# Last FFN post-norm given four scratch halves instead of two, and the following pre-norm's square sums moved from the vector engine to the tensor engine

A Trainium2 kernel in raw Bass, reviewed for correctness before it was run.

## The reference

~~~python
import jax, jax.numpy as jnp
from jax import lax
import numpy as np
D_MODEL = 1024
BATCH = 1
SEQ = 512
DEPTH = 1
MIX_WIDTH = D_MODEL
CONV_WIDTH = MIX_WIDTH // 2
CONV_GROUPS = 8
CONV_K = 3
MLSTM_HEADS = 4
MLSTM_V_DIM = (MIX_WIDTH - CONV_WIDTH) // MLSTM_HEADS
MLSTM_QK_DIM = MLSTM_V_DIM // 2
CHUNK = 128
D_FF = 2816
FFN_RESIDUAL_SCALE = 0.5
EPS = 1e-6
NEG_INF = -1e30
IN_SIZES = (CONV_WIDTH, CONV_WIDTH, CONV_WIDTH,
            MLSTM_HEADS * MLSTM_QK_DIM, MLSTM_HEADS * MLSTM_QK_DIM,
            MLSTM_HEADS * MLSTM_V_DIM, MLSTM_HEADS * MLSTM_V_DIM,
            2 * MLSTM_HEADS, 2 * MLSTM_HEADS)
W_IN_COLS = sum(IN_SIZES)
def rmsnorm(x, g):
    x32 = x.astype(jnp.float32)
    y = x32 * lax.rsqrt(jnp.mean(x32 * x32, axis=-1, keepdims=True) + EPS)
    return (y * g.astype(jnp.float32)).astype(x.dtype)
def swiglu(x, w_in, w_out):
    gate, up = jnp.split(x @ w_in, 2, axis=-1)
    return (jax.nn.silu(gate) * up) @ w_out
def mlstm_chunkwise(q, k, v, li, lf):
    B, H, S, DK = q.shape
    DV = v.shape[-1]
    NC = S // CHUNK
    q = q.reshape(B, H, NC, CHUNK, DK)
    k = k.reshape(B, H, NC, CHUNK, DK)
    v = v.reshape(B, H, NC, CHUNK, DV)
    li = li.reshape(B, H, NC, CHUNK)
    lf = lf.reshape(B, H, NC, CHUNK)
    b = jnp.cumsum(lf, axis=-1)
    g = b[..., -1]
    causal = jnp.tril(jnp.ones((CHUNK, CHUNK), dtype=bool))
    D = jnp.where(causal, b[..., :, None] - b[..., None, :] + li[..., None, :], NEG_INF)
    m_intra = jnp.max(D, axis=-1)
    w = g[..., None] - b + li
    m_chunk = jnp.max(w, axis=-1)
    e = jnp.exp(w - m_chunk[..., None])
    C_chunk = jnp.einsum('bhcl,bhclk,bhclv->bhckv', e, k, v)
    n_chunk = jnp.einsum('bhcl,bhclk->bhck', e, k)
    def step(carry, inp):
        C, n, m = carry
        g_c, Cc, nc, mc = inp
        m_new = jnp.maximum(g_c + m, mc)
        a = jnp.exp(g_c + m - m_new)
        s = jnp.exp(mc - m_new)
        C_new = a[..., None, None] * C + s[..., None, None] * Cc
        n_new = a[..., None] * n + s[..., None] * nc
        return (C_new, n_new, m_new), (C, n, m)
    init = (jnp.zeros((B, H, DK, DV), jnp.float32),
            jnp.zeros((B, H, DK), jnp.float32),
            jnp.full((B, H), NEG_INF, jnp.float32))
    xs = (jnp.moveaxis(g, 2, 0), jnp.moveaxis(C_chunk, 2, 0),
          jnp.moveaxis(n_chunk, 2, 0), jnp.moveaxis(m_chunk, 2, 0))
    _, (C_prev, n_prev, m_prev) = lax.scan(step, init, xs)
    C_prev = jnp.moveaxis(C_prev, 0, 2)
    n_prev = jnp.moveaxis(n_prev, 0, 2)
    m_prev = jnp.moveaxis(m_prev, 0, 2)
    m_inter = b + m_prev[..., None]
    m_t = jnp.maximum(m_inter, m_intra)
    P = jnp.exp(D - m_t[..., None]) * jnp.einsum('bhctk,bhcsk->bhcts', q, k)
    inter = jnp.exp(m_inter - m_t)
    numer = inter[..., None] * jnp.einsum('bhctk,bhckv->bhctv', q, C_prev) \
        + jnp.einsum('bhcts,bhcsv->bhctv', P, v)
    denom = inter * jnp.einsum('bhctk,bhck->bhct', q, n_prev) + jnp.sum(P, axis=-1)
    h = numer / jnp.maximum(jnp.abs(denom), jnp.exp(-m_t))[..., None]
    return h.reshape(B, H, S, DV)
def mixer(xn, w_in, conv_w, conv_b, gate_i_bias, gate_f_bias, head_gain, w_out):
    Bsz, S, _ = xn.shape
    H, DK, DV = MLSTM_HEADS, MLSTM_QK_DIM, MLSTM_V_DIM
    split_points = [int(p) for p in np.cumsum(IN_SIZES)[:-1]]
    bg, cg, hc, q, k, v, o, ig, fg = jnp.split(xn @ w_in, split_points, axis=-1)
    u = cg * hc
    u = lax.conv_general_dilated(u, conv_w[:, None, :].astype(u.dtype), window_strides=(1,),
                                 padding=[(1, 1)], dimension_numbers=('NWC', 'WIO', 'NWC'),
                                 feature_group_count=CONV_WIDTH)
    y_conv = bg * (u + conv_b.astype(u.dtype))
    def heads(t, d):
        return t.reshape(Bsz, S, H, d).transpose(0, 2, 1, 3).astype(jnp.float32)
    qh = heads(q, DK) * (DK ** -0.5)
    kh = heads(k, DK)
    vh = heads(v, DV)
    li = (ig.astype(jnp.float32) + gate_i_bias.astype(jnp.float32)).reshape(Bsz, S, 2, H).transpose(2, 0, 3, 1)
    lf = jax.nn.log_sigmoid(fg.astype(jnp.float32) + gate_f_bias.astype(jnp.float32)).reshape(Bsz, S, 2, H).transpose(2, 0, 3, 1)
    h_fwd = mlstm_chunkwise(qh, kh, vh, li[0], lf[0])
    flip = lambda t: jnp.flip(t, axis=2)
    h_bwd = flip(mlstm_chunkwise(flip(qh), flip(kh), flip(vh), flip(li[1]), flip(lf[1])))
    h = h_fwd + h_bwd
    h = h * lax.rsqrt(jnp.mean(h * h, axis=-1, keepdims=True) + EPS) \
        * head_gain.astype(jnp.float32).reshape(H, 1, DV)
    h = h.transpose(0, 2, 1, 3).reshape(Bsz, S, H * DV).astype(xn.dtype)
    y_mlstm = jax.nn.sigmoid(o) * h
    return jnp.concatenate([y_conv, y_mlstm], axis=-1) @ w_out
def first_inputs(seed: int = 0) -> dict:
    key = jax.random.key(seed)
    ks = jax.random.split(key, 20)
    H = MLSTM_HEADS
    def nrm(k, shape, scale):
        return jax.random.normal(k, shape, jnp.float32) * scale
    def gain(k, n):
        return 1.0 + 0.05 * jax.random.normal(k, (DEPTH, n), jnp.float32)
    f_bias = jnp.tile(jnp.linspace(3.0, 6.0, H, dtype=jnp.float32), 2)[None, :] + nrm(ks[12], (DEPTH, 2 * H), 0.1)
    return {
        'x': jax.random.normal(ks[0], (BATCH, SEQ, D_MODEL), jnp.float32),
        'norm_ffn1_pre': gain(ks[1], D_MODEL),
        'norm_ffn1_post': gain(ks[2], D_MODEL),
        'w_ffn1_in': nrm(ks[3], (DEPTH, D_MODEL, 2 * D_FF), D_MODEL ** -0.5),
        'w_ffn1_out': nrm(ks[4], (DEPTH, D_FF, D_MODEL), D_FF ** -0.5),
        'norm_mix_pre': gain(ks[5], D_MODEL),
        'norm_mix_post': gain(ks[6], D_MODEL),
        'w_mix_in': nrm(ks[7], (DEPTH, D_MODEL, W_IN_COLS), D_MODEL ** -0.5),
        'conv_w': nrm(ks[8], (DEPTH, CONV_K, CONV_WIDTH), CONV_K ** -0.5),
        'conv_b': nrm(ks[9], (DEPTH, CONV_WIDTH), 0.02),
        'gate_i_bias': nrm(ks[10], (DEPTH, 2 * H), 0.1),
        'gate_f_bias': f_bias,
        'mlstm_norm': gain(ks[11], H * MLSTM_V_DIM),
        'w_mix_out': nrm(ks[13], (DEPTH, MIX_WIDTH, D_MODEL), MIX_WIDTH ** -0.5),
        'norm_ffn2_pre': gain(ks[14], D_MODEL),
        'norm_ffn2_post': gain(ks[15], D_MODEL),
        'w_ffn2_in': nrm(ks[16], (DEPTH, D_MODEL, 2 * D_FF), D_MODEL ** -0.5),
        'w_ffn2_out': nrm(ks[17], (DEPTH, D_FF, D_MODEL), D_FF ** -0.5),
    }
def first_block(x, norm_ffn1_pre, norm_ffn1_post, w_ffn1_in, w_ffn1_out,
              norm_mix_pre, norm_mix_post, w_mix_in, conv_w, conv_b,
              gate_i_bias, gate_f_bias, mlstm_norm, w_mix_out,
              norm_ffn2_pre, norm_ffn2_post, w_ffn2_in, w_ffn2_out):
    for l in range(DEPTH):
        h = swiglu(rmsnorm(x, norm_ffn1_pre[l]), w_ffn1_in[l], w_ffn1_out[l])
        x = x + FFN_RESIDUAL_SCALE * rmsnorm(h, norm_ffn1_post[l])
        h = mixer(rmsnorm(x, norm_mix_pre[l]), w_mix_in[l], conv_w[l], conv_b[l],
                  gate_i_bias[l], gate_f_bias[l], mlstm_norm[l], w_mix_out[l])
        x = x + rmsnorm(h, norm_mix_post[l])
        h = swiglu(rmsnorm(x, norm_ffn2_pre[l]), w_ffn2_in[l], w_ffn2_out[l])
        x = x + FFN_RESIDUAL_SCALE * rmsnorm(h, norm_ffn2_post[l])
    return x
N_HEADS = 16
HEAD_DIM = D_MODEL // N_HEADS
D_ATTN = N_HEADS * HEAD_DIM
BLOCK_Q = 128
SB_SCALE = HEAD_DIM ** -0.5
POOL_WINDOWS = (2, 4, 8, 16)
N_POOL_GROUPS = len(POOL_WINDOWS)
D_POOL = D_MODEL
POOL_GROUP_DIM = D_POOL // N_POOL_GROUPS
SPLITS = (D_ATTN, D_ATTN, D_ATTN, D_ATTN, D_POOL, D_POOL, D_MODEL, D_MODEL)
IN_COLS = sum(SPLITS)
def rms_norm(x, gain):
    xf = x.astype(jnp.float32)
    y = xf * lax.rsqrt(jnp.mean(xf * xf, axis=-1, keepdims=True) + EPS)
    return (y * gain.astype(jnp.float32)).astype(x.dtype)
def stick_breaking_attention(q, k, v):
    S = q.shape[2]
    outs = []
    for i in range(S // BLOCK_Q):
        q0, q1 = i * BLOCK_Q, (i + 1) * BLOCK_Q
        qb = q[:, :, q0:q1]
        kb = k[:, :, :q1]
        vb = v[:, :, :q1]
        z = jnp.einsum('bhqd,bhkd->bhqk', qb, kb).astype(jnp.float32) * SB_SCALE
        q_pos = jnp.arange(q0, q1)[:, None]
        k_pos = jnp.arange(q1)[None, :]
        mask = k_pos < q_pos
        log_1m_beta = jnp.where(mask, -jax.nn.softplus(z), 0.0)
        suffix = lax.cumsum(log_1m_beta, axis=3, reverse=True) - log_1m_beta
        w = jnp.where(mask, jnp.exp(jax.nn.log_sigmoid(z) + suffix), 0.0)
        outs.append(jnp.einsum('bhqk,bhkd->bhqd', w.astype(vb.dtype), vb))
    return jnp.concatenate(outs, axis=2)
def multiscale_causal_pool(u, pool_w, pool_scale):
    B, S, _ = u.shape
    uf = u.astype(jnp.float32)
    pos_count = jnp.arange(S) + 1
    diffs = []
    for g, win in enumerate(POOL_WINDOWS):
        ug = uf[:, :, g * POOL_GROUP_DIM:(g + 1) * POOL_GROUP_DIM]
        cs = jnp.cumsum(ug, axis=1)
        cs_shift = jnp.pad(cs, ((0, 0), (win, 0), (0, 0)))[:, :S]
        count = jnp.minimum(pos_count, win).astype(jnp.float32)[None, :, None]
        diffs.append((cs - cs_shift) / count - ug)
    d = jnp.stack(diffs, axis=2).astype(u.dtype)
    mixed = jnp.einsum('bsgc,gcd->bsgd', d, pool_w).reshape(B, S, D_POOL)
    return mixed * pool_scale
def hybrid_layer(x, c, norm_gain, w_ada, b_ada, w_in, pool_w, pool_scale,
                 w_branch_a, w_branch_b, w_out):
    B, S, D = x.shape
    mod = jax.nn.silu(c) @ w_ada + b_ada
    shift, scale, gate = jnp.split(mod, 3, axis=-1)
    h = rms_norm(x, norm_gain) * (1.0 + scale[:, None, :]) + shift[:, None, :]
    proj = h @ w_in
    offs = np.cumsum(SPLITS)[:-1].tolist()
    q, k, v, z_a, u, z_b, m_a, m_b = jnp.split(proj, offs, axis=-1)
    to_heads = lambda t: t.reshape(B, S, N_HEADS, HEAD_DIM).transpose(0, 2, 1, 3)
    attn = stick_breaking_attention(to_heads(q), to_heads(k), to_heads(v))
    attn = attn.transpose(0, 2, 1, 3).reshape(B, S, D_ATTN)
    p_a = (attn * jax.nn.silu(z_a)) @ w_branch_a
    pooled = multiscale_causal_pool(u, pool_w, pool_scale)
    p_b = (pooled * jax.nn.silu(z_b)) @ w_branch_b
    merged = jax.nn.sigmoid(m_a) * p_a + jax.nn.sigmoid(m_b) * p_b
    out = merged @ w_out
    return x + gate[:, None, :] * out
def second_inputs(seed: int = 0) -> dict:
    key = jax.random.key(seed)
    ks = jax.random.split(key, 13)
    f32 = jnp.float32
    nrm = lambda k, shape, s: jax.random.normal(k, shape, f32) * s
    return {
        "x": nrm(ks[0], (BATCH, SEQ, D_MODEL), 1.0),
        "c": nrm(ks[1], (BATCH, D_MODEL), 1.0),
        "norm_gain": 1.0 + nrm(ks[2], (DEPTH, D_MODEL), 0.05),
        "w_ada": nrm(ks[3], (DEPTH, D_MODEL, 3 * D_MODEL), 0.5 * D_MODEL ** -0.5),
        "b_ada": nrm(ks[4], (DEPTH, 3 * D_MODEL), 0.01),
        "w_in": nrm(ks[5], (DEPTH, D_MODEL, IN_COLS), D_MODEL ** -0.5),
        "pool_w": nrm(ks[6], (DEPTH, N_POOL_GROUPS, POOL_GROUP_DIM, POOL_GROUP_DIM), POOL_GROUP_DIM ** -0.5),
        "pool_scale": 1.0 + nrm(ks[7], (DEPTH, D_POOL), 0.1),
        "w_branch_a": nrm(ks[8], (DEPTH, D_ATTN, D_MODEL), D_ATTN ** -0.5),
        "w_branch_b": nrm(ks[9], (DEPTH, D_POOL, D_MODEL), D_POOL ** -0.5),
        "w_out": nrm(ks[10], (DEPTH, D_MODEL, D_MODEL), D_MODEL ** -0.5),
        "final_gain": 1.0 + nrm(ks[11], (D_MODEL,), 0.05),
    }
def second_block(x, c, norm_gain, w_ada, b_ada, w_in, pool_w, pool_scale,
              w_branch_a, w_branch_b, w_out, final_gain):
    for l in range(DEPTH):
        x = hybrid_layer(x, c, norm_gain[l], w_ada[l], b_ada[l], w_in[l], pool_w[l],
                         pool_scale[l], w_branch_a[l], w_branch_b[l], w_out[l])
    return rms_norm(x, final_gain)
def setup_inputs(seed=0):
    out = dict(first_inputs(seed))
    for name, value in second_inputs(seed + 1).items():
        if name != "x":
            out[name + "_2"] = value
    return out
def reference(
    x, norm_ffn1_pre, norm_ffn1_post, w_ffn1_in, w_ffn1_out, norm_mix_pre, norm_mix_post,
    w_mix_in, conv_w, conv_b, gate_i_bias, gate_f_bias, mlstm_norm, w_mix_out, norm_ffn2_pre,
    norm_ffn2_post, w_ffn2_in, w_ffn2_out, c_2, norm_gain_2, w_ada_2, b_ada_2, w_in_2, pool_w_2,
    pool_scale_2, w_branch_a_2, w_branch_b_2, w_out_2, final_gain_2,
):
    x = first_block(
        x, norm_ffn1_pre, norm_ffn1_post, w_ffn1_in, w_ffn1_out, norm_mix_pre, norm_mix_post,
        w_mix_in, conv_w, conv_b, gate_i_bias, gate_f_bias, mlstm_norm, w_mix_out,
        norm_ffn2_pre, norm_ffn2_post, w_ffn2_in, w_ffn2_out,
    )
    return second_block(
        x, c_2, norm_gain_2, w_ada_2, b_ada_2, w_in_2, pool_w_2, pool_scale_2, w_branch_a_2,
        w_branch_b_2, w_out_2, final_gain_2,
    )
_drawn_inputs = setup_inputs
def setup_inputs(seed=0):
    import zlib
    import numpy as np
    out = dict(_drawn_inputs(seed))
    spreads = {}
    factors = {'conv_b': 4.475,
     'gate_i_bias': 8.0,
     'mlstm_norm': 3.189,
     'norm_ffn2_post': 3.614,
     'norm_gain_2': 8.0,
     'b_ada_2': 8.0,
     'pool_scale_2': 8.0}
    for name, (base, spread) in spreads.items():
        noise = np.random.default_rng([zlib.crc32(name.encode()), seed]).standard_normal(out[name].shape)
        drawn = base * np.exp(spread * noise) if base else spread * noise
        out[name] = __import__('jax').numpy.asarray(drawn.astype(out[name].dtype))
    for name, factor in factors.items():
        out[name] = (out[name] * factor).astype(out[name].dtype)
    return out
~~~

## The kernel before

This version passed the check below.

Parts that the change does not touch are left out, as marked.

~~~python
import concourse.bass as bass
from concourse import mybir
from contextlib import ExitStack
fp32 = mybir.dt.float32
f32r = mybir.dt.float32r
bf16 = mybir.dt.bfloat16
ALU = mybir.AluOpType
ACT = mybir.ActivationFunctionType
AX = mybir.AxisListType
P = 128
T = 512
TB = T // P
D = 1024
KD = D // P
FF = 2816
KF = FF // P
SLOT = 2048
CB = SLOT // KD
EPS = 1e-6
NEG = -1e30
ORDER = [7, 6, 5, 4, 2, 3, 0, 1]
PAIR = [6, 4, 2, 0]
COLS = slice(0, T // 2), slice(T // 2, T)
HEADS = 4
DK = 64
DV = 128
CONV = 512
QO, KO, VO, OO, GO = 3 * CONV, 3 * CONV + 256, 3 * CONV + 512, 3 * CONV + 1024, 3 * CONV + 1536
PAIRS = 8
WINDOWS = (2, 4, 8, 16)
ZSCALE = 0.125
NFO = KF // 2
PLAIN = (2, 2)
SEVEN = tuple(NFO - n for n in PLAIN)
PLAIN_AT, SEVEN_AT = (0, PLAIN[0]), (0, SEVEN[0])
PRODS = 7
S_F1I = 0
S_F1O = S_F1I + 2 * PLAIN[0]
S_MIX = S_F1O + NFO
S_MO = S_MIX + 12
S_F2I = S_MO + 4
S_F2O = S_F2I + 2 * PLAIN[1]
S_ATT = S_F2O + NFO
S_POOL = S_ATT + 2 * PAIRS
S_FIN = S_POOL + 9
S_OUT = S_FIN + 16
S_END = S_OUT + 4
POOL_ORDER = [("u", 0), ("u", 1), ("z", 0), ("u", 2), ("z", 1), ("u", 3), ("z", 2), ("z", 3)]
MIXER = [(0, "qk", {6: [("spread",)], 7: [("rows", 0)]}),
# ... lines 50 to 68 left out
V_STEPS = [("ada", 0), ("spread",), ("ada", 1), ("ada", 2), ("ada", 3), ("ada", 4), ("ada", 5)]
WORK = {}
# ... lines 71 to 75 left out
MIX_PE = {}
# ... lines 77 to 82 left out
MIX_OUT = (0, 2, 3, 1)
PRODUCTS = ("B11", "T1", "T2", "B22", "T3", "B21", "T4")
T_SUMS = {"T1": 1, "T2": 2, "T3": 3, "T4": 4}
S_READY = {"T1": 1, "B22": 2, "T3": 3, "T2": 4}
OPENS = ("B11", "T1", "B21")
RING = (0, 1, 2, 3, 0, 1, 2)
ADA = 3 * D // 4
BANK1, BANK2, BANK5 = (0, 1), 4, 5
MIX_READ = {entry[:2]: n + 1 for n, entry in enumerate(MIXER)}
ATT_PE = {0: [("Q", 0, 0), ("Q", 0, 1), ("PV", 1), ("V",)], 1: [("Q", 0, 2)], 2: [("Q", 0, 3)], 4: [("T", 0, 0), ("Q", 1, 0)],
          5: [("T", 0, 1)], 7: [("Q", 1, 1), ("T", 0, 2), ("Q", 1, 2)], 8: [("T", 0, 3)], 9: [("Q", 1, 3)],
          10: [("PV", 0), ("T", 1, 0)], 12: [("T", 1, 1)], 13: [("T", 1, 2)], 15: [("T", 1, 3)]}
ATT_ACT = {0: [("v2",), ("Q", 0, 0), ("sum", 1), ("Q", 0, 1), ("hi", 0, 0), ("V",)], 1: [("Q", 0, 2)], 2: [("Q", 0, 3), ("gah",)],
# ... lines 96 to 98 left out
ATT_DVE = {0: [("Q", 0, 0), ("sum", 1), ("gate",), ("Q", 0, 1), ("lo", 0, 0), ("V",)], 1: [("Q", 0, 2)],
# ... lines 100 to 102 left out
ATT_LATE = ("PV", 1), ("sum", 1), ("gate",), ("gah",), ("gal",)
# ... lines 104 to 118 left out
def program(nc, a, out):
    with ExitStack() as ctx:
        keep = ctx
        def sb(name, shape, dt=fp32, where=None):
            return (where or keep).enter_context(nc.sbuf_tensor(name, shape, dt))
        def sem(name):
            return ctx.enter_context(nc.semaphore(name))
# ... lines 126 to 181 left out
        with ExitStack() as phase:
# ... lines 183 to 188 left out
            E = sb("E", [P, 2, TB, T], where=phase)
# ... lines 190 to 246 left out
        ps = ctx.enter_context(nc.psum_tensor("ps", [P, 8, T], fp32))
# ... lines 248 to 302 left out
        for name, rows in vectors:
            col[name] = n_par
            n_par += rows
        def pcol(name, k):
            return par[:, col[name] + k:col[name] + k + 1]
        def load_vectors(engine, names, loaded):
# ... lines 309 to 311 left out
        def flat(ap):
            n = len(ap.shape)
            letters = " ".join("abc"[:n])
            return ap if n == 1 else ap.rearrange(f"{letters} -> ({letters})")
        def wview(name):
            w = a[name]
            w = w.rearrange("o r c -> (o r) c") if len(w.shape) == 3 else w
            return w.rearrange("(k p) c -> p k c", p=P)
        W1I, W1O = wview("w_ffn1_in"), wview("w_ffn1_out")
        W2I, W2O = wview("w_ffn2_in"), wview("w_ffn2_out")
        WMI, WMO = wview("w_mix_in"), wview("w_mix_out")
        WHI, WHO = wview("w_in_2"), wview("w_out_2")
        WBA, WBB = wview("w_branch_a_2"), wview("w_branch_b_2")
        WAD = wview("w_ada_2")
        PWV = a["pool_w_2"].rearrange("o g (k p) c -> p (o g k) c", p=P)
        evacuated = {slot: (pf_done, n) for slot, n in MIX_READ.items()}
        R_F1, R_MO, R_F2, R_OUT = 0, NFO, NFO + 4, 2 * NFO + 4
        HALVED = {1: 0, 3: 1}
        BANKS = {0: 0, 1: 15, 2: 30, 3: 37}
        def whole(o, last, j):
            return (bank_done, BANKS[o] + j + 1) if j < 7 else (slot_used, last + 1)
        def half_whole(o, last, h, j):
            return (bank_done, BANKS[o] + 8 * h + j + 1) if 8 * h + j < 15 else (slot_used, last + 1)
        X_DVE = 4
        FIRST, OTHER = slice(SLOT // 2, SLOT), slice(0, SLOT // 2)
        XB = {0: 0, 1: X_DVE, 2: X_DVE + 2, 3: X_DVE + 4, 4: X_DVE + 8}
        XO = {1: 0, 2: 6, 3: 12}
        ACC = {0: 0, 1: 6, 2: 10, 3: 12, 4: 16, 5: 18, 6: 24, 7: 27}
        NORM = {0: 0, 1: 1, 2: 3, 3: 4, 4: 6, 5: 7, 6: 8, 7: 9}
        READY = {0: 0, 1: 16, 2: 32, 3: 48}
        T_OF = {1: 0, 3: 1, 5: 2, 6: 3, 7: 4}
        OUT_BANKS = ((4, 6), (5, 7))
        OT_ACT, OT_DVE = [1, 4, 5, 6], [2, 3, 7, 8]
        def span(direction, b):
            return (b * P, T) if direction == 0 else (0, (b + 1) * P)
        def gc_at(i):
            return i * (i + 1) // 2 * P + i
        def wt_of(i):
            return Wt[:, i * (i + 1) // 2 * P:(i + 1) * (i + 2) // 2 * P]
        HALF = slice(0, DK), slice(DK, 2 * DK)
        def sq6(j):
            return hid[:, j, :]
        def sq_of(o, h, q):
            tile = ((hid[:, 4:8, :], hid[:, 16:20, :]), (Sx, Mb))[o][h]
            return tile[:, q, :]
        def sq2_of(o, h):
            if o and h == 0:
                return Sx[:]
            return hid[:, (4, 16)[h]:(8, 20)[h], :]
        def by_pair(ap):
            return ap.rearrange("p (c t) -> p c t", c=2)
        def gained_of(o, h, c):
            if o == 0:
                return hid[:, 8 + 4 * h + c // 2, COLS[c % 2]]
            return E[:, h, c // 2, COLS[c % 2]]
        def gained_pair(o, h, q):
            c = PAIR[q]
            return by_pair(hid[:, 8 + 4 * h + c // 2, :] if o == 0 else E[:, h, c // 2, :])
        BASE_IN = S_F1I, S_F2I
        AHEAD = {S_MIX + 1: 1, S_F2I + 1: 2, S_F2I + 3: 3}
        OWN = S_MIX + 1, S_F2I + 1
        def weights(n):
            return (xh, xl) if n in OWN else (wh[n % 2], wl[n % 2])
        X_BANK = (0, 1, 2, 3), (4, 5, 0, 1)
        X_COPY = {(0, 0): "dve", (0, 1): "dve", (0, 2): "act", (0, 3): "act", (1, 0): "act", (1, 1): "act", (1, 2): "dve", (1, 3): "dve"}
        def x_turned(h, j):
            return ps[:, X_BANK[h][j // 4 * 2 + j % 2], COLS[ORDER[j] > ORDER[j ^ 2]]]
        def x_pair(h, q):
# ... lines 380 to 409 left out
        spare = nc.dram_tensor("spare", (64, T), fp32, kind="Internal").ap()
        block = ctx.enter_context(nc.Block())
        @block.sync
        def _(sp):
            def x_block(b):
                sp.dma_start(xtok[:, b, :], a["x"][0, b * P:(b + 1) * P, :]).then_inc(x_in[b], 16)
            for b in range(2):
                x_block(b)
            def load(n, source):
                w = raw[n % 2][:, :].rearrange("p (k c) -> p k c", k=source.shape[1])
                sp.dma_start(w, source).then_inc(raw_full[n % 2], 16)
            def load_two(n, left, right):
                w = raw[n % 2][:, :].rearrange("p (k c) -> p k c", k=KD)
# ... lines 423 to 526 left out
        def _(pool):
# ... lines 528 to 554 left out
            def add_residual(stage):
                for h in range(2):
                    for q in range(1, 4):
                        c = PAIR[q]
                        pool.wait_ge(t_done, 8 * T_OF[stage] + 4 * h + q + 1)
                        nc.gpsimd.tensor_tensor(xT[:, c:c + 2, COLS[h]], by_pair(tt[:, q % 2, :]), xT[:, c:c + 2, COLS[h]],
                                                ALU.add).then_inc(x_odd, 1)
            def ada_load(i, b):
                pool.dma_start(ada_raw[:, b, :, :], WAD[:, 4 * b:4 * b + 4, bass.ds(i * ADA, ADA)]).then_inc(ada_in[b], 16)
# ... lines 564 to 571 left out
            nc.gpsimd.memset(gh[:].bitcast(fp32), 0.0)
            nc.gpsimd.memset(gl[:].bitcast(fp32), 0.0).then_inc(gpad, 1)
            add_residual(1)
            pool.wait_ge(slot_used, S_MIX + 2)
            nc.gpsimd.memset(ql[:].bitcast(fp32), 0.0)
            nc.gpsimd.memset(vS[:, :, :, P:P + 1], 1.0)
            nc.gpsimd.memset(ux[:, :, 0:1], 0.0)
            nc.gpsimd.memset(ux[:, :, T + 1:T + 2], 0.0).then_inc(edges, 1)
            pool.wait_ge(mrow_done, 1)
            pool.dma_start(spare[:, :], mrow[:, :]).then_inc(row_out, 16)
            pool.wait_ge(row_out, 16)
            for p in range(2):
                for u in range(4):
                    if p:
                        pool.wait_ge(E_done, u + 1)
                    row = 32 * (u % 2) + 2 * p + u // 2
                    pool.dma_start(Mb[:, u, :], spare[row:row + 1, :].partition_broadcast(P)).then_inc(row_in[u], 16)
            add_residual(3)
            pool.wait_ge(slot_used, S_ATT)
            nc.gpsimd.memset(vph[:].bitcast(fp32), 0.0)
            nc.gpsimd.memset(kl[:].bitcast(fp32), 0.0)
            for i in range(TB):
                last = nc.gpsimd.memset(Gc[:, gc_at(i + 1) - 1:gc_at(i + 1)], 1.0)
            last.then_inc(att_init, 1)
            for j in range(1, KD - 1, 2):
                k = ORDER[j]
                pool.wait_ge(t_done, 8 * T_OF[5] + j + 1)
                nc.gpsimd.tensor_tensor(xT[:, k, :], tt[:, j % 2, :], xT[:, k, :], ALU.add).then_inc(x_odd, 1)
            for h in range(2):
                for q in range(1, 4 - h):
                    pool.wait_ge(sq_done, 8 * 7 + 4 * h + q + 1)
                    if q > 1:
                        pool.wait_ge(acc_step, ACC[7] + 4 * h + q - 1)
                    nc.gpsimd.tensor_tensor(facc[:, h, :], fsq[:, 4 * h, :] if q == 1 else facc[:, h, :], fsq[:, 4 * h + q, :],
                                            ALU.add).then_inc(acc_step, 1)
                if h == 0:
                    pool.wait_ge(acc_step, ACC[7] + 3)
                    nc.gpsimd.tensor_tensor(fold[:, COLS[0]], facc[:, 0, COLS[0]], facc[:, 0, COLS[1]], ALU.add).then_inc(acc_step, 1)
        @block.scalar
        def _(act):
            chain = Chain(act, act_self)
            load_vectors(act, vectors[:1], gain_in)
            act.wait_ge(ident_done, 1)
            nc.scalar.activation(scrap[:, 0:1], zero1[:], ACT.Copy)
            load_vectors(act, vectors[1:], par_in)
            def hi(n, i=0):
                step = landed[n] - landed[n - 2] if n >= 2 else 16
                act.wait_ge(raw_full[n % 2], i * step + landed[n])
                if n >= 2:
                    act.wait_ge(slot_used, i * 2 + (n - 1))
                nc.scalar.activation(wh[n % 2][:], raw[n % 2][:], ACT.Copy).then_inc(hi_done, 2 if n + 1 in AHEAD else 1)
            def hi_ahead(n):
                act.wait_ge(raw_full[n % 2], landed[n])
                nc.scalar.activation(weights(n)[0][:], raw[n % 2][:], ACT.Copy).then_inc(ahead_hi, 1)
            def squares(stage, ready, banks=False):
                for j, k in enumerate(ORDER):
# ... lines 628 to 630 left out
                    elif j >= 2:
                        act.wait_ge(acc_step, ACC[stage] + max(1, j - 2))
                    elif stage:
                        act.wait_ge(*((acc_step, ACC[stage]) if j == 0 else (sum_done, NORM[stage])))
                    if stage != 6:
                        target = sq[:, j % 2, :]
                    source = xT[:, k, :] if not banks else ps[:, k, :] if k < 7 else h7[:]
                    nc.scalar.activation(target, source, ACT.Square).then_inc(sq_done, 1)
            def root(stage, h=None):
                act.wait_ge(var_done, NORM[stage] + (h or 0) + 1)
                part = r4[:] if h is None else r4[:, 2 * h:2 * h + 2]
                nc.scalar.activation(part, part, ACT.Sqrt).then_inc(rstd_done, 1)
            def load_root(n):
                nc.scalar.activation(scrap[:, n:n + 1], zero1[:], ACT.Sqrt)
            def pre_norm(stage, pre, x_stage, shift=False):
                squares(stage, lambda j, k: act.wait_ge(*((x_ready, XB[x_stage] + j // 2 + 1) if j % 2 == 0 else (x_odd, XO[x_stage] + j // 2 + 1))))
                root(stage)
                for j, k in enumerate(ORDER):
                    act.wait_ge(t_done, 8 * T_OF[stage] + j + 1)
                    if shift:
                        nc.scalar.activation(ah[:, k, :], tt[:, j % 2, :], ACT.Identity, bias=mod[:, k:k + 1]).then_inc(ah_done, 1)
                    else:
                        nc.scalar.activation(ah[:, k, :], tt[:, j % 2, :], ACT.Copy).then_inc(ah_done, 1)
            def turned_hi(h, j):
                k = ORDER[j]
                act.wait_ge(xt_mm, KD * h + (j | 2) + 1)
                if j & 2:
                    act.wait_ge(a_ready, KD * h + j - 1)
                nc.scalar.activation(ah[:, k, COLS[h]], x_turned(h, j), ACT.Copy, scale=pcol("norm_ffn1_pre", k)).then_inc(ah_done, 1)
            def x_copy(h, q):
                assert X_COPY[h, q] == "act"
                act.wait_ge(a_ready, KD * h + q // 2 * 4 + q % 2 + 3)
                nc.scalar.activation(*x_pair(h, q), ACT.Copy).then_inc(x_act, 1)
            def carry_over(stage, last, gain, x_stage, pre_gain):
                o, base = HALVED[stage], 8 * HALVED[stage]
                def squared(h, q):
# ... lines 667 to 669 left out
                    if h == 1 and q == 0:
                        nc.scalar.activation(target[:, 0, :], ps[:, 6, COLS[1]], ACT.Square)
                        act.wait_ge(h7_done, o + 1)
                        nc.scalar.activation(target[:, 1, :], h7[:, COLS[0]], ACT.Square).then_inc(sq_done, 1)
                    else:
                        nc.scalar.activation(target, ps[:, c:c + 2, COLS[h]], ACT.Square).then_inc(sq_done, 1)
                def read_out(h, q):
                    for c in range(PAIR[q], PAIR[q] + 2):
# ... lines 678 to 680 left out
                def spread_copy(h):
                    act.wait_ge(t_done, base + 4 * h + 1)
                    nc.scalar.activation(rstd[:, COLS[h]], ps[:, (7, 5)[h], COLS[0]], ACT.Copy).then_inc(rs_done, 1)
                def high(h, q):
                    act.wait_ge(*((x_ready, XB[x_stage] + h + 1) if q == 0 else (x_odd, XO[x_stage] + 3 * h + q)))
                    for k in ORDER[2 * q:2 * q + 2]:
                        nc.scalar.activation(ah[:, k, COLS[h]], xT[:, k, COLS[h]], ACT.Copy, scale=pcol(pre_gain, k)).then_inc(ah_done, 1)
                def next_square(h, q):
                    c = PAIR[q]
                    act.wait_ge(sum_done, NORM[stage] + h + 1)
                    nc.scalar.activation(by_pair(sq2_of(o, h)[:, q, :]), xT[:, c:c + 2, COLS[h]], ACT.Square).then_inc(sq_done, 1)
                for q in range(4):
                    squared(0, q)
# ... lines 694 to 723 left out
            def gained_x(f, k):
                nc.scalar.activation(xg(f, k), xT[:, k, :], ACT.Copy, scale=pcol(("norm_ffn1_pre", "norm_ffn2_pre")[f], k)).then_inc(xg_done, 1)
            def ffn(f, stage, base_in, base_out, first):
                def unit(j, i=0):
# ... lines 728 to 751 left out
                def high(k, i, n):
# ... lines 753 to 757 left out
                    nc.scalar.activation(ring_of(wh, f, k), weight_of(f, name), ACT.Copy).then_inc(p_hi, 1)
                def moving_sum(target, source):
                    act.wait_ge(s_sum, 4 * f + {"S1": 1, "S3": 2, "S2": 3, "S4": 4}[source])
                    at = {"S1": (1, 1), "S3": (1, 0), "S2": (0, 0), "S4": (0, 1)}[source]
                    nc.scalar.activation(target, xg_quarter(f, *at), ACT.Copy).then_inc(s_hi, 1)
# ... lines 763 to 1131 left out
            def last_square(c):
                act.wait_ge(x_ready, XB[4] + 8 + 6 + c + 1)
                nc.scalar.activation(fsq[:, 7, COLS[c]], xT[:, PAIR[3] + c, COLS[1]], ACT.Square).then_inc(sq_done, 1)
            def gained(h, k):
                nc.scalar.activation(fin[:, k, COLS[h]], xT[:, k, COLS[h]], ACT.Copy, scale=pcol("final_gain_2", k)).then_inc(t_done, 1)
            def read_out(n):
                act.wait_ge(ot_mm, OT_ACT[n])
# ... lines 1139 to 1147 left out
            root(7, 0)
            act.wait_ge(rstd_done, NORM[7] + 1)
            read_out(0)
            final_square(1, 2)
# ... lines 1152 to 1157 left out
            root(7, 1)
            act.wait_ge(rstd_done, NORM[7] + 2)
            read_out(2)
            read_out(3)
        @block.vector
        def _(dve):
# ... lines 1164 to 1171 left out
            def inverse(stage, bank):
                dve.wait_ge(sum_done, NORM[stage] + 1)
                if stage in (0, 4):
                    chain.link(nc.vector.tensor_scalar(v4[:], ps[:, bank, 0:T:P], 1.0 / D, EPS, ALU.mult, ALU.add))
# ... lines 1176 to 1183 left out
            def variance(stage, bank, spread=True):
                inverse(stage, bank)
                dve.wait_ge(*((rb_done if spread else rstd_done), NORM[stage] + 1))
            def half_variance(stage, bank, h):
                dve.wait_ge(sum_done, NORM[stage] + h + 1)
                part = r4[:, 2 * h:2 * h + 2]
                if stage == 1:
# ... lines 1191 to 1193 left out
                nc.vector.reciprocal(part, part).then_inc(var_done, 1)
            def pre_norm(stage, pre, gain, between, shift=False):
                inverse(stage, 6)
                between()
                dve.wait_ge(rb_done, NORM[stage] + 1)
                def scaled(j):
                    if j >= 2:
                        dve.wait_ge(a_ready, READY[pre] + j - 1)
                    k = ORDER[j]
                    nc.vector.scalar_tensor_tensor(tt[:, j % 2, :], xT[:, k, :], gain(k), ps[:, 6, :], ALU.mult, ALU.mult).then_inc(t_done, 1)
                scaled(0)
                for j, k in enumerate(ORDER):
# ... lines 1206 to 1211 left out
                    else:
                        nc.vector.tensor_tensor(al[:, k, :], tt[:, j % 2, :], ah[:, k, :].bitcast(fp32), ALU.subtract).then_inc(a_ready, 1)
            def turned_lo(h, j):
                k = ORDER[j]
# ... lines 1216 to 1218 left out
            def x_copy(h, q):
                assert X_COPY[h, q] == "dve"
                nc.vector.tensor_copy(*x_pair(h, q)).then_inc(x_ready, 1)
            def carry_over(stage, last, gain, x_stage, pre, pre_gain, early):
                o, base = HALVED[stage], 8 * HALVED[stage]
                def squares_added(h, q):
                    dve.wait_ge(sq_done, 8 * stage + 4 * h + q + 1)
                    if h or q == 2:
                        dve.wait_ge(*((sum_done, NORM[stage] + 1) if q == 1 else (acc_step, ACC[stage] + 2 * h + 1)))
                    nc.vector.tensor_tensor(acc[:], sq_of(o, h, 0) if q == 1 else acc[:], sq_of(o, h, q), ALU.add).then_inc(acc_step, 1)
                def normed(h, q):
                    n = 4 * h + q
                    if n >= 2:
                        p = n - 2
                        dve.wait_ge(*((x_ready, XB[x_stage] + p // 4 + 1) if p % 4 == 0 else (x_odd, XO[x_stage] + 3 * (p // 4) + p % 4)))
                    dve.wait_ge(ev_done, base + n + 1)
                    dve.wait_ge(*((rb_done, NORM[stage] + h + 1) if q == 0 else (rs_done, 2 * o + h + 1)))
                    spread = ps[:, (7, 5)[h], COLS[0]] if q == 0 else rstd[:, COLS[h]]
                    target = by_pair(tt[:, q % 2, :])
                    if n == 4:
                        nc.vector.tensor_tensor(target[:, 0, :], gained_of(o, 1, 6), spread, ALU.mult)
                        nc.vector.scalar_tensor_tensor(target[:, 1, :], h7[:, COLS[0]], pcol(gain, 7), spread, ALU.mult, ALU.mult).then_inc(t_done, 1)
                    else:
                        nc.vector.tensor_tensor(target, gained_pair(o, h, q), spread.unsqueeze(1).to_broadcast([P, 2, T // 2]),
                                                ALU.mult).then_inc(t_done, 1)
                def added(h):
                    c = PAIR[0]
                    dve.wait_ge(t_done, base + 4 * h + 1)
                    nc.vector.tensor_tensor(xT[:, c:c + 2, COLS[h]], by_pair(tt[:, 0, :]), xT[:, c:c + 2, COLS[h]], ALU.add).then_inc(x_ready, 1)
                def low(h, q):
                    for j in (2 * q, 2 * q + 1):
# ... lines 1250 to 1253 left out
                def next_squares(h, step):
                    tile = sq2_of(o, h)
                    if step == 0:
                        dve.wait_ge(sq_done, 8 * (stage + 1) + 4 * h + 4)
                        chain.link(nc.vector.tensor_tensor(tile[:, 0:2, :], tile[:, 0:2, :], tile[:, 2:4, :], ALU.add))
                    else:
                        nc.vector.tensor_tensor(tile[:, 0, :], tile[:, 0, :], tile[:, 1, :], ALU.add).then_inc(acc_step, 1)
                squares_added(0, 1)
                squares_added(0, 2)
                dve.wait_ge(*half_whole(o, last, 1, 0))
                nc.vector.tensor_copy(h7[:, COLS[0]], ps[:, 7, COLS[1]]).then_inc(h7_done, 1)
                half_variance(stage, 7, 0)
                normed(0, 0)
# ... lines 1267 to 1277 left out
                normed(1, 0)
                added(1)
                normed(1, 1)
                low(1, 0)
                normed(1, 2)
                if not early:
                    next_squares(0, 0)
                low(1, 1)
                normed(1, 3)
                if not early:
                    next_squares(0, 1)
                low(1, 2)
                low(1, 3)
                if early:
                    next_squares(0, 0)
                    next_squares(0, 1)
                next_squares(1, 0)
                next_squares(1, 1)
            def add_squares(stage):
                for j in range(1, 7):
                    dve.wait_ge(sq_done, 8 * stage + j + 1)
                    dve.wait_ge(*((sum_done, NORM[stage]) if j == 1 else (acc_step, ACC[stage] + j - 1)))
                    nc.vector.tensor_tensor(acc[:], sq[:, 0, :] if j == 1 else acc[:], sq[:, j % 2, :], ALU.add).then_inc(acc_step, 1)
            def post_norm(stage, o, last, gain, x_stage):
                add_squares(stage)
                variance(stage, 7)
                def scaled(j):
                    if j >= 2:
                        dve.wait_ge(*((x_ready, XB[x_stage] + j // 2) if j % 2 == 0 else (x_odd, XO[x_stage] + j // 2)))
                    k = ORDER[j]
                    dve.wait_ge(*whole(o, last, j))
                    nc.vector.scalar_tensor_tensor(tt[:, j % 2, :], ps[:, k, :] if j else h7[:], pcol(gain, k), rstd[:] if j else ps[:, 7, :],
                                                   ALU.mult, ALU.mult).then_inc(t_done, 1)
                def added(j):
                    k = ORDER[j]
                    dve.wait_ge(t_done, 8 * T_OF[stage] + j + 1)
                    nc.vector.tensor_tensor(xT[:, k, :], tt[:, j % 2, :], xT[:, k, :], ALU.add).then_inc(x_odd if j % 2 else x_ready, 1)
                scaled(0)
                chain.link(nc.vector.tensor_copy(rstd[:], ps[:, 7, :]))
                for j in range(KD):
                    if j + 1 < KD:
                        scaled(j + 1)
                    if j % 2 == 0 or j == KD - 1:
                        added(j)
                for j in range(5, 8):
                    dve.wait_ge(sq_done, 8 * 6 + j + 1)
                    dve.wait_ge(*((sum_done, NORM[6]) if j == 5 else (acc_step, ACC[6] + j - 5)))
                    nc.vector.tensor_tensor(acc[:], sq6(4) if j == 5 else acc[:], sq6(j), ALU.add).then_inc(acc_step, 1)
            def ffn(f, stage, base_in, base_out, first):
                r2 = rstd[:].unsqueeze(1).to_broadcast([P, 2, T])
                r_half = [rstd[:, COLS[h]].unsqueeze(1).to_broadcast([P, 2, T // 2]) for h in range(2)]
                def unit(j, i=0):
                    dve.wait_ge(rhi_done, i * 2 + ((R_F1, R_F2)[f] + j + 1))
                    nc.vector.tensor_tensor(rl(j), hid[:, bass.ds(i * 4 + 2 * j, 2), :], rh(j).bitcast(fp32), ALU.subtract).then_inc(rlo_done, 1)
                first_pair = SEVEN_AT[f]
                last = first_pair + SEVEN[f] - 1
                def scaled_gate(i):
                    dve.wait_ge(slot_used, i * 2 + (base_in + 1))
                    bank = 6 if isinstance(i, int) and i == 0 else 0
                    nc.vector.tensor_tensor(gt, ps[:, bank:bank + 2, :], r2, ALU.mult).then_inc(gt_done, 1)
                def plain_hidden(i):
                    dve.wait_ge(silu_done, i + (PLAIN_AT[f] + 1))
                    dve.wait_ge(slot_used, i * 2 + (base_in + 2))
                    nc.vector.tensor_tensor(hid[:, bass.ds(i * 2, 2), :], sg, ps[:, 2:4, :], ALU.mult).then_inc(hid_ready, 1)
                def plain():
                    if f:
                        lo_ahead(base_in + 3)
                        lo(base_in + 2)
                        inverse(stage, 4)
                    else:
                        inverse(stage, 4)
                        lo(base_in + 3)
                    dve.wait_ge(rb_done, NORM[stage] + 1)
                    chain.link(nc.vector.tensor_copy(rstd[:], ps[:, 4, :]))
                    scaled_gate(0)
# ... lines 1353 to 1356 left out
                def weight_sum(name, i, n, before=True):
# ... lines 1358 to 1365 left out
                    nc.vector.tensor_tensor(target, left, right, ALU.subtract).then_inc(t_sum, 1)
                def moving_low(low, high, source, n):
                    dve.wait_ge(s_hi, 4 * f + n)
                    nc.vector.tensor_tensor(low, source, high.bitcast(fp32), ALU.subtract).then_inc(s_ready, 1)
                def hidden(i, par, h):
                    n = first_pair + par
# ... lines 1372 to 1444 left out
                if f:
                    dve.wait_ge(x_odd, XO[2] + 6)
                weight_sum("T1", 0, first_pair, before=f > 0)
                dve.wait_ge(s_sum, 4 * f + 3)
# ... lines 1449 to 1923 left out
        def _(pe):
# ... lines 1925 to 2040 left out
            def ffn(f, pre, stage, base_in, base_out, o):
# ... lines 2042 to 2095 left out
                def pair_halves():
# ... lines 2097 to 2121 left out
                    def sums_and_spread(j):
                        if j == 0:
                            pe.wait_ge(acc_step, ACC[4] + 2)
                            next_sums(1, 4)
                        elif j == 2:
# ... lines 2127 to 2184 left out
            def mixer_step(kind, *step):
# ... lines 2186 to 2191 left out
                elif kind == "sums":
                    pe.wait_ge(rs_done, 2)
                    pe.wait_ge(acc_step, ACC[2] + 2)
                    next_sums(0, 5)
                elif kind == "spread":
# ... lines 2197 to 2263 left out
            for step in V_STEPS:
                mixer_step(*step)
            for j in range(KD):
                half_slot(S_MIX + 1, 1, j, 2)
            for n, (p, what, during) in list(enumerate(MIXER))[2:]:
                if n >= 3:
                    pe.wait_ge(*evacuated[MIXER[n - 2][:2]])
                if n == 2:
                    pe.wait_ge(mod_done, 1)
                def steps(k):
                    for step in MIX_PE.get(8 * n + k, ()):
                        mixer_step(*step)
                in_slot(S_MIX + n, 0, 2 * (n % 2), (ah, al), steps=steps)
            def free(c):
                if c == 4:
                    pe.wait_ge(wk_free, len(WORK))
                    pe.wait_ge(h_done, 8)
                if c == 0:
                    pe.wait_ge(*evacuated[1, "hc"])
                if c == 2:
                    pe.wait_ge(*evacuated[1, "bg"])
            for j in range(3):
                moving = (yh[:, j, :, :], yl[:, j, :, :]) if j < 2 else (ah[:, 0:2, :], al[:, 0:2, :])
                out_slot(S_MO + j, 0, moving, R_MO + j + 1, first=j == 0, blocks=[4, 5, 6, 7, 0, 1, 2, 3], before=free if j == 0 else None)
            last_halves(S_F2I - 1, (ah[:, 2:4, :], al[:, 2:4, :]), R_MO + 4, 1, 3)
            ffn(1, 2, 4, S_F2I, S_F2O, 2)
            pe.wait_ge(t_done, 8 * T_OF[5] + 2)
            for j in range(5):
                if j == 4:
                    keep_busy(7, 8)
                if j < 4:
                    pe.wait_ge(sq_done, 8 * 6 + j + 1)
                else:
                    pe.wait_ge(acc_step, ACC[6] + 3)
                source = sq6(j) if j < 4 else acc[:]
                for b in range(TB):
                    last = nc.tensor.matmul(ps[:, 6, b * P:(b + 1) * P], source[:, b * P:(b + 1) * P], ones[:],
                                            start=j == 0 and b == 0, stop=j == 4 and b == TB - 1)
            last.then_inc(sum_done, 1)
            spread(6, 6)
            keep_busy(7, 7)
            def att_step(step, r):
                kind, h = step[0], step[1] if len(step) > 1 else 0
                if kind == "Q":
                    i = step[2]
                    idx, n = 4 * h + i, (i + 1) * P
                    if idx == 0:
                        pe.wait_ge(qe_done, r * 3 + 3)
                        pe.wait_ge(ke_done, r + 1)
                    pe.wait_ge(sig_done, r * 8 + max(idx - 1, 0))
                    bank = ps[:, 4 + idx % 2, :]
                    nc.tensor.matmul(bank[:, 0:n], q2[:, h, i * P:n], k2[:, h, 0:n], start=True, stop=False)
                    nc.tensor.matmul(bank[:, 0:n], q2[:, h, i * P:n], kl[:, h, 0:n], start=False, stop=False)
                    nc.tensor.matmul(bank[:, i * P:n], identb[:], maskS[:], start=False, stop=True).then_inc(q_mm, 1)
                elif kind == "V":
                    pe.wait_ge(ve_done, r + 1)
                    pe.wait_ge(tlo_done, r * 8)
                    for b in range(TB):
                        last = nc.tensor.transpose(ps[:, 6, b * P:(b + 1) * P], v2[:, b * P:(b + 1) * P], ident[:])
                    last.then_inc(v_mm, 1)
                elif kind == "T":
                    i = step[2]
                    idx = 4 * h + i
                    pe.wait_ge(w_done, r * 8 + (idx + 1))
                    if idx == 0:
# ... lines 2329 to 2414 left out
            def chunk(h, j):
                c = ORDER[j]
                if h:
                    pe.wait_ge(x_ready, XB[4] + j + 1)
                for kk in range(2):
                    at = slice(kk * D + c * P, kk * D + (c + 1) * P)
# ... lines 2421 to 2423 left out
            def turn(b, side):
# ... lines 2425 to 2427 left out
                last.then_inc(ot_mm, 1)
            def final_sums(bank, source, first, last):
                for b in range(2):
                    end = nc.tensor.matmul(ps[:, bank, b * P:(b + 1) * P], source[:, b * P:(b + 1) * P], ones[:],
                                           start=first and b == 0, stop=last and b == 1)
                if last:
                    end.then_inc(sum_done, 1)
            base = 8 * T_OF[7]
            pe.wait_ge(lo_done, n + 1)
# ... lines 2437 to 2441 left out
            pe.wait_ge(t_done, base + 4)
            pe.wait_ge(x_ready, XB[4] + 8 + 2)
            turn(0, 1)
            chunk(1, 4)
            pe.wait_ge(acc_step, ACC[7] + 4)
            final_sums(7, fold[:, COLS[0]], True, True)
            chunk(1, 5)
            pe.wait_ge(t_done, base + 8)
            pe.wait_ge(x_ready, XB[4] + 8 + 4)
            turn(0, 0)
            turn(1, 0)
            pe.wait_ge(var_done, NORM[7] + 1)
            turn(1, 1)
            chunk(1, 6)
# ... lines 2456 to 2458 left out
            turn(2, 1)
            pe.wait_ge(acc_step, ACC[7] + 6)
            pe.wait_ge(x_ready, XB[4] + 8 + 5)
            final_sums(ORDER[4], facc[:, 1, COLS[0]], True, False)
            final_sums(ORDER[4], facc[:, 1, COLS[1]], False, False)
            for c in range(2):
                pe.wait_ge(sq_done, 8 * 7 + 8 + c)
                final_sums(ORDER[4], fsq[:, 7, COLS[c]], False, c == 1)
            pe.wait_ge(ota_done, 2)
# ... lines 2468 to 2473 left out
def kernel(**inputs):
# ... lines 2475 to 2480 left out
    for name, value in inputs.items():
        value = np.ascontiguousarray(value)
        arrays["in_" + name] = value
        aps[name] = nc.dram_tensor("in_" + name, value.shape, m.dt.from_np(value.dtype), kind="ExternalInput").ap()
    out = nc.dram_tensor("out_0", (1, T, D), m.dt.float32, kind="ExternalOutput").ap()
# ... lines 2486 to 2488 left out
~~~

## The change

The post-norm of the second FFN gets deeper scratch buffering: `t_of(j)` alternates between `tt` and the now idle `sq`. The vector engine can then run two blocks further ahead of the residual adds, which it shares with GpSimd. The sum of squares for the next pre-norm is taken entirely by matmuls with `ones` over all eight blocks of `hid`, so three vector addits and their `acc_step` counts disappear. Short filler matmuls between the later blocks keep the tensor engine's clock up.

~~~diff
--- before.py
+++ after.py
@@ -335,9 +335,9 @@
         X_DVE = 4
         FIRST, OTHER = slice(SLOT // 2, SLOT), slice(0, SLOT // 2)
         XB = {0: 0, 1: X_DVE, 2: X_DVE + 2, 3: X_DVE + 4, 4: X_DVE + 8}
         XO = {1: 0, 2: 6, 3: 12}
-        ACC = {0: 0, 1: 6, 2: 10, 3: 12, 4: 16, 5: 18, 6: 24, 7: 27}
+        ACC = {0: 0, 1: 6, 2: 10, 3: 12, 4: 16, 5: 18, 7: 24}
         NORM = {0: 0, 1: 1, 2: 3, 3: 4, 4: 6, 5: 7, 6: 8, 7: 9}
         READY = {0: 0, 1: 16, 2: 32, 3: 48}
         T_OF = {1: 0, 3: 1, 5: 2, 6: 3, 7: 4}
         OUT_BANKS = ((4, 6), (5, 7))
@@ -348,8 +348,10 @@
             return i * (i + 1) // 2 * P + i
         def wt_of(i):
             return Wt[:, i * (i + 1) // 2 * P:(i + 1) * (i + 2) // 2 * P]
         HALF = slice(0, DK), slice(DK, 2 * DK)
+        def t_of(j):
+            return (tt, sq)[j // 2 % 2][:, j % 2, :]
         def sq6(j):
             return hid[:, j, :]
         def sq_of(o, h, q):
             tile = ((hid[:, 4:8, :], hid[:, 16:20, :]), (Sx, Mb))[o][h]
@@ -595,9 +597,9 @@
             last.then_inc(att_init, 1)
             for j in range(1, KD - 1, 2):
                 k = ORDER[j]
                 pool.wait_ge(t_done, 8 * T_OF[5] + j + 1)
-                nc.gpsimd.tensor_tensor(xT[:, k, :], tt[:, j % 2, :], xT[:, k, :], ALU.add).then_inc(x_odd, 1)
+                nc.gpsimd.tensor_tensor(xT[:, k, :], t_of(j), xT[:, k, :], ALU.add).then_inc(x_odd, 1)
             for h in range(2):
                 for q in range(1, 4 - h):
                     pool.wait_ge(sq_done, 8 * 7 + 4 * h + q + 1)
                     if q > 1:
@@ -1301,29 +1303,25 @@
             def post_norm(stage, o, last, gain, x_stage):
                 add_squares(stage)
                 variance(stage, 7)
                 def scaled(j):
-                    if j >= 2:
-                        dve.wait_ge(*((x_ready, XB[x_stage] + j // 2) if j % 2 == 0 else (x_odd, XO[x_stage] + j // 2)))
+                    if j >= 4:
+                        dve.wait_ge(*((x_ready, XB[x_stage] + j // 2 - 1) if j % 2 == 0 else (x_odd, XO[x_stage] + j // 2 - 1)))
                     k = ORDER[j]
                     dve.wait_ge(*whole(o, last, j))
-                    nc.vector.scalar_tensor_tensor(tt[:, j % 2, :], ps[:, k, :] if j else h7[:], pcol(gain, k), rstd[:] if j else ps[:, 7, :],
+                    nc.vector.scalar_tensor_tensor(t_of(j), ps[:, k, :] if j else h7[:], pcol(gain, k), rstd[:] if j else ps[:, 7, :],
                                                    ALU.mult, ALU.mult).then_inc(t_done, 1)
                 def added(j):
                     k = ORDER[j]
                     dve.wait_ge(t_done, 8 * T_OF[stage] + j + 1)
-                    nc.vector.tensor_tensor(xT[:, k, :], tt[:, j % 2, :], xT[:, k, :], ALU.add).then_inc(x_odd if j % 2 else x_ready, 1)
+                    nc.vector.tensor_tensor(xT[:, k, :], t_of(j), xT[:, k, :], ALU.add).then_inc(x_odd if j % 2 else x_ready, 1)
                 scaled(0)
                 chain.link(nc.vector.tensor_copy(rstd[:], ps[:, 7, :]))
                 for j in range(KD):
                     if j + 1 < KD:
                         scaled(j + 1)
                     if j % 2 == 0 or j == KD - 1:
                         added(j)
-                for j in range(5, 8):
-                    dve.wait_ge(sq_done, 8 * 6 + j + 1)
-                    dve.wait_ge(*((sum_done, NORM[6]) if j == 5 else (acc_step, ACC[6] + j - 5)))
-                    nc.vector.tensor_tensor(acc[:], sq6(4) if j == 5 else acc[:], sq6(j), ALU.add).then_inc(acc_step, 1)
             def ffn(f, stage, base_in, base_out, first):
                 r2 = rstd[:].unsqueeze(1).to_broadcast([P, 2, T])
                 r_half = [rstd[:, COLS[h]].unsqueeze(1).to_broadcast([P, 2, T // 2]) for h in range(2)]
                 def unit(j, i=0):
@@ -2287,19 +2285,15 @@
                 out_slot(S_MO + j, 0, moving, R_MO + j + 1, first=j == 0, blocks=[4, 5, 6, 7, 0, 1, 2, 3], before=free if j == 0 else None)
             last_halves(S_F2I - 1, (ah[:, 2:4, :], al[:, 2:4, :]), R_MO + 4, 1, 3)
             ffn(1, 2, 4, S_F2I, S_F2O, 2)
             pe.wait_ge(t_done, 8 * T_OF[5] + 2)
-            for j in range(5):
-                if j == 4:
-                    keep_busy(7, 8)
-                if j < 4:
-                    pe.wait_ge(sq_done, 8 * 6 + j + 1)
-                else:
-                    pe.wait_ge(acc_step, ACC[6] + 3)
-                source = sq6(j) if j < 4 else acc[:]
+            for j in range(KD):
+                pe.wait_ge(sq_done, 8 * 6 + j + 1)
                 for b in range(TB):
-                    last = nc.tensor.matmul(ps[:, 6, b * P:(b + 1) * P], source[:, b * P:(b + 1) * P], ones[:],
-                                            start=j == 0 and b == 0, stop=j == 4 and b == TB - 1)
+                    last = nc.tensor.matmul(ps[:, 6, b * P:(b + 1) * P], sq6(j)[:, b * P:(b + 1) * P], ones[:],
+                                            start=j == 0 and b == 0, stop=j == KD - 1 and b == TB - 1)
+                if j > 3:
+                    keep_busy(7, 2)
             last.then_inc(sum_done, 1)
             spread(6, 6)
             keep_busy(7, 7)
             def att_step(step, r):
~~~

## The check

The check is the build for the chip, then a run in the instruction-level simulator with its race detector on. The run must end, and the outputs must be finite and agree with the reference within bounds. The ways it can end:

A. it passes
B. a data race: two accesses to the same memory (SBUF, PSUM or DRAM) that nothing orders, a PSUM bank conflict among them
C. a semaphore race: a wait that different increments can meet, or an increment or clear that is not ordered with a wait and can change what the wait sees
D. deadlock or hang: instructions wait on each other for ever, whether the build finds the cycle, the simulator stops, or the run times out
E. NaN or inf turns up in an output or on the way
F. wrong values: finite, but they differ from the reference by more than the check allows
G. a read of memory that was never written or still holds another tile's data, or an access out of bounds
H. the build refuses the kernel: no space, an operand or instruction that the hardware rules do not allow, or a check of the builder such as low-precision accumulation
I. the chip stops the program with an error

## The review, before the run

**Scratch reuse.** `t_of(j)` gives `tt` for j = 0, 1, 4, 5 and `sq` for j = 2, 3, 6, 7.
- `scaled(4)` rewrites `tt[:, 0]` after x_ready `XB+1`, so `added(0)` has finished.
- `scaled(5)` rewrites `tt[:, 1]` after x_odd `XO+1`, so Pool's j=1 has finished.
- `scaled(6)` waits `XB+2`, so `added(2)` has finished.
- `scaled(7)` waits `XO+2`, so Pool's j=3 has finished.

As buffer guards, all four are right.

**First write into `sq`.** ACT's stage 5 squares are read by `add_squares` and by the PE sums. `variance` waits on `sum_done` before `scaled(2)`, which closes this. Stage 6 squares go to `hid` through `sq6`, so they do not touch `sq`.

**acc_step.** Stage 5 adds 6 to 18, giving 24. The three stage 6 increments are gone and `ACC[7]` is 24. The stage 7 waits are written relative to `ACC[7]`. `squares` skips `ACC[stage]` only if its unshown lines branch on stage 6, which `if stage != 6` suggests.

**PE sums.** Each block waits `sq_done, 8 * 6 + j + 1`. `start` is set only at j=0, b=0 and `stop` only at the end. Bank 6 is free after `t_done >= base+2`, because `scaled(1)` was its last reader. Bank 7 is free too, because `scaled(0)` and the `rstd` copy precede `scaled(1)`. `keep_busy(7, 2)` appears to stay in bank 7. `last.then_inc` is attached after fillers have been emitted, but it still names the sum matmul. Only the summation order changes numerically.

**x_odd: the place that deserves the least trust.** In stage 5 this semaphore has two producers. Pool increments it for j = 1, 3, 5 (`range(1, KD - 1, 2)`). The vector engine increments it for j = 7 (`x_odd if j % 2 else x_ready`). With `XO[3] = 12`, the intended values are 13, 14, 15 from Pool and 16 from the vector engine. ACT's stage 6 squares rely on that numbering: block j=5 waits x_odd >= 15 and j=7 waits >= 16.

Before the change, `scaled(7)` waited `XO + 7 // 2` = 15. Pool's j=5 increment therefore came before `added(7)`. That wait protected a buffer and also put the two producers in order.

Now `scaled(7)` waits `XO + 7 // 2 - 1` = 14, which covers only Pool's j=1 and j=3. The vector engine's remaining path has these waits:
- `scaled(6)` waits on x_ready 2 past its base.
- `added(6)` and `added(7)` wait on t_done, which the vector engine itself raises.
- `whole(...)` waits on PE counts.

None of these depends on Pool's j=5. Pool's j=5 needs only `t_done >= base+6` and does not depend on `added(7)`.

The third and fourth increments of x_odd are therefore unordered. ACT's wait for 15 can be met by Pool 1, Pool 3 and the vector engine's 7. ACT would then square `xT[:, ORDER[5], :]` while Pool may still be adding into it.

In time, Pool probably wins. After `scaled(5)` the vector engine still issues `added(4)`, `scaled(6)`, `scaled(7)`, `added(6)` and `added(7)`, against one Pool add. The Trainium skill page "GPSIMD Engine Reference" puts such an add at about twice the vector engine's cost. Values would then come out right, but timing does not order semaphore increments, and a race detector judges the ordering. The same ambiguity weakens the `tt[:, 1]` reuse in pre-norm 6, whose order after Pool's j=5 runs through that ACT wait.

No circular wait appears, because every changed threshold is lower than before or is met by an earlier producer. No shape changes and no new tile is allocated.

Chances: A 0.10, B 0.06, C 0.77, D 0.01, E 0.01, F 0.02, G 0.01, H 0.02, I 0.00.

Forecast: C

## The result

The version failed with a semaphore race.

~~~text
SemaphoreRace: DVE (I-3960) increments semaphore 125:x_odd from 15 to 16 and is not ordered after Activation (I-1806)'s wait for it >= 15, which can be met by Pool (I-553) (incremented it to 15) and also by this update: on hardware the wait may pass after either.
~~~

## The repair

A later version passed the same check. Against the failing version:

~~~diff
--- before.py
+++ after.py
@@ -1307,18 +1307,20 @@
                     if j >= 4:
                         dve.wait_ge(*((x_ready, XB[x_stage] + j // 2 - 1) if j % 2 == 0 else (x_odd, XO[x_stage] + j // 2 - 1)))
                     k = ORDER[j]
                     dve.wait_ge(*whole(o, last, j))
                     nc.vector.scalar_tensor_tensor(t_of(j), ps[:, k, :] if j else h7[:], pcol(gain, k), rstd[:] if j else ps[:, 7, :],
                                                    ALU.mult, ALU.mult).then_inc(t_done, 1)
                 def added(j):
                     k = ORDER[j]
                     dve.wait_ge(t_done, 8 * T_OF[stage] + j + 1)
+                    if j == KD - 1:
+                        dve.wait_ge(x_odd, XO[x_stage] + 3)
                     nc.vector.tensor_tensor(xT[:, k, :], t_of(j), xT[:, k, :], ALU.add).then_inc(x_odd if j % 2 else x_ready, 1)
                 scaled(0)
                 chain.link(nc.vector.tensor_copy(rstd[:], ps[:, 7, :]))
                 for j in range(KD):
                     if j + 1 < KD:
                         scaled(j + 1)
                     if j % 2 == 0 or j == KD - 1:
                         added(j)
             def ffn(f, stage, base_in, base_out, first):
~~~

## Why

**The fault.** `x_odd` has two producers in the last post-norm. Earlier, `add_residual(1)` and `add_residual(3)` raise it by 2 × 3 = 6 each, so stage 5 starts at 12, which is `XO[3]`. In stage 5 Pool adds blocks j = 1, 3, 5 (`range(1, KD - 1, 2)`). The vector engine adds block 7, with `.then_inc(x_odd if j % 2 else x_ready, 1)`. The intended numbering is 13, 14, 15 from Pool and 16 from the vector engine.

ACT relies on that numbering. In the squares of the next pre-norm, odd blocks wait for `XO[x_stage] + j // 2 + 1`. With `XO[3]`, block 5 waits for 12 + 2 + 1 = 15.

Before the change, `scaled(7)` waited for `XO[x_stage] + j // 2` = 12 + 3 = 15. That wait guarded the reuse of `tt[:, 1, :]`. It also kept the vector engine from reaching `added(7)` until Pool's third increment had landed, so 15 could only mean that Pool's block 5 was done.

With four scratch halves the buffer guard is rightly one step looser: `XO[x_stage] + j // 2 - 1` = 14. That covers Pool's blocks 1 and 3. `added(7)` itself waits only on `t_done`, which the vector engine raises. Nothing then holds it behind Pool's block 5. This order becomes legal:

- Pool finishes blocks 1 and 3, and `x_odd` is 14.
- The vector engine runs `scaled(7)`, `added(6)` and `added(7)`, and `x_odd` is 15.
- ACT's wait for 15 passes while Pool may still be adding into `xT[:, ORDER[5], :]`.

The tool reports this ambiguity. In its run Pool reached 15 first and the vector engine went "from 15 to 16". The update still had no order after ACT's wait and could equally have met it. The values in the message fit block 5's wait for 15 and block 7's increment. The pre-norm call that passes the stage number is left out.

**The repair.** It adds two lines to `added`:

`if j == KD - 1:`
`dve.wait_ge(x_odd, XO[x_stage] + 3)`

The vector engine now waits for 15 before its own increment, and it has no earlier `x_odd` increment in this stage. The 15 can therefore come only from Pool's three adds. ACT's wait for 15 then proves that block 5 is finished, and its wait for 16 proves block 7. This restores the lost order and is a cure, not a way of quieting the check.

It adds no circular wait. Pool's block 5 needs `t_done` at 8 × 2 + 5 + 1 = 22, which `scaled(5)` raises earlier in the same vector stream. The wait also sits after `scaled(7)` and `added(6)`, so the looser scratch guard keeps its purpose.

**What was not at fault in itself.** The repair leaves `t_of`, the weaker scratch guards, the `ACC` renumbering, the eight-block matmul sums and the `keep_busy(7, 2)` fillers as they were, and the repaired version passes. The weaker guard for `scaled(7)` exposed the fault only by dropping a side effect. As a buffer guard it is sound.

**Not settled.** The failing run stopped at the race, so it does not show whether its output would have been wrong. Giving block 7 its own semaphore would also separate the producers; this was not run.

## On a chip

It could do harm on a chip: by the code, ACT may square a block of `xT` that Pool is still adding to, which could give a wrong norm with no error, and the tool says the wait may pass after either increment. Three vector instructions follow the wait for 14 against one Pool add, so Pool may often win. However, `added(6)` and `added(7)` each have two SBUF inputs, and by the Trainium skill page "SBUF — State Buffer" such instructions can block a Pool instruction that reads SBUF; no chip run is shown.

## The review in hindsight

The forecast and its cause were right. The deciding step was to ask what the old wait did besides guard a buffer: "That wait protected a buffer and also put the two producers in order." With the numbers 13 to 16 written out, the drop from 15 to 14 showed at once that block 5 and block 7 were no longer ordered. Listing the vector engine's remaining waits then closed the other routes.

One small weakness is in the timing remark. It counts five vector instructions after `scaled(5)` against one Pool add. If Pool is behind, the tighter count starts at the wait for 14, which leaves only `scaled(7)`, `added(6)` and `added(7)`. It also leaves out the SBUF port that Pool shares with the vector engine. The review did not rest the forecast on this remark, so the result is unaffected.

A second weakness is the remark that the ambiguity weakens the `tt[:, 1]` reuse in pre-norm 6. ACT's wait for 16 before block 7 needs all four increments of the stage, Pool's block 5 among them. The matmul sums wait for block 7's square before they raise `sum_done`, and `inverse` waits for `sum_done` before pre-norm 6 rewrites `tt`. That order therefore held even in the failing version.

## What to carry to other kernels

When extra buffering lets a wait be loosened, list everything the old wait ordered, not only the buffer it guarded. If two engines increment one semaphore, write out which engine produces each value and find the wait that fixes that order. If the loosened wait was the one, put an explicit wait for the other engine's count just before the later increment, as this repair does, and check that no other increment can meet that wait.
